# A change to a kernel

A Trainium2 kernel in raw Bass. Each change is traced through the code before it is run; then its result is given, and at the end why.

## The inputs

From the reference program:

~~~python
D_MODEL = 1024
BATCH = 1
SEQ = 1024
DEPTH = 1
DEC_BATCH = 1
DEC_SEQ = 32
PAST_LEN = 1024
CHUNK = 64
D_MIX = D_MODEL
D_RET = D_MIX // 2
H_RET = 4
DK_RET = D_RET // H_RET
DV_RET = DK_RET
D_CONV = D_MIX - D_RET
CONV_W = 3
D_IN = 4 * D_RET + 3 * D_CONV
ROPE_THETA = 10000.0
RMS_EPS = 1e-6
PEER_HEADS = 8
N_KEYS = 128
N_EXPERTS = N_KEYS * N_KEYS
PEER_TOPK = 16
D_KEY = 256
D_KEY_HALF = D_KEY // 2
PEER_BLOCK = 256
kernel_name = "hybrid_retention_shortconv_peer_stream_step"
_drawn_inputs = setup_inputs
def setup_inputs(seed: int = 0) -> dict:
    key = jax.random.key(seed)
    ks = jax.random.split(key, 16)
    nrm = jax.random.normal
    f32 = jnp.float32
    return {
        "x_prompt": nrm(ks[0], (BATCH, SEQ, D_MODEL), f32),
        "x_sample": nrm(ks[1], (DEC_BATCH, DEC_SEQ, D_MODEL), f32),
        "state_ret": nrm(ks[2], (DEPTH, DEC_BATCH, H_RET, DK_RET, DV_RET), f32),
        "state_conv": nrm(ks[3], (DEPTH, DEC_BATCH, CONV_W - 1, D_CONV), f32),
        "norm_mix_g": 1.0 + 0.02 * nrm(ks[4], (DEPTH, D_MODEL), f32),
        "w_in": nrm(ks[5], (DEPTH, D_MODEL, D_IN), f32) * D_MODEL ** -0.5,
        "conv_w": nrm(ks[6], (DEPTH, CONV_W, D_CONV), f32) * CONV_W ** -0.5,
        "w_out": nrm(ks[7], (DEPTH, D_MIX, D_MODEL), f32) * D_MIX ** -0.5,
        "norm_ffn_g": 1.0 + 0.02 * nrm(ks[8], (DEPTH, D_MODEL), f32),
        "peer_wq": nrm(ks[9], (DEPTH, D_MODEL, PEER_HEADS * D_KEY), f32) * D_MODEL ** -0.5,
        "peer_keys1": nrm(ks[10], (DEPTH, PEER_HEADS, N_KEYS, D_KEY_HALF), f32) * D_KEY_HALF ** -0.5,
        "peer_keys2": nrm(ks[11], (DEPTH, PEER_HEADS, N_KEYS, D_KEY_HALF), f32) * D_KEY_HALF ** -0.5,
        "peer_u": nrm(ks[12], (DEPTH, N_EXPERTS, D_MODEL), f32) * D_MODEL ** -0.5,
        "peer_v": nrm(ks[13], (DEPTH, N_EXPERTS, D_MODEL), f32) * PEER_HEADS ** -0.5,
        "norm_final_g": 1.0 + 0.02 * nrm(ks[14], (D_MODEL,), f32),
    }
def setup_inputs(seed=0):
    import zlib
    import numpy as np
    out = dict(_drawn_inputs(seed))
    spreads = {}
    factors = {'norm_ffn_g': 2.89, 'norm_final_g': 2.874}
    for name, (base, spread) in spreads.items():
        noise = np.random.default_rng([zlib.crc32(name.encode()), seed]).standard_normal(out[name].shape)
        drawn = base * np.exp(spread * noise) if base else spread * noise
        out[name] = __import__('jax').numpy.asarray(drawn.astype(out[name].dtype))
    for name, factor in factors.items():
        out[name] = (out[name] * factor).astype(out[name].dtype)
    return out
~~~

## The kernel

This version passes the check below. Parts that the changes do not touch are left out, as marked.

~~~python
from contextlib import ExitStack
import concourse.bass as bass
from concourse import mybir
F32 = mybir.dt.float32
I32 = mybir.dt.int32
U32 = mybir.dt.uint32
ALU = mybir.AluOpType
ACT = mybir.ActivationFunctionType
AX_X = mybir.AxisListType.X
P = 128
D = 1024
KC = D // P
# ... lines 13 to 15 left out
TILES = SEQ // P
SAMPLE = TILES
H = 4
RET = H * P
CH = (D - RET) // P
# ... lines 21 to 31 left out
CONV_UNITS = 3 * CH
EPS = 1e-6
LOWEST = -3.0e38
GROUPS = [(0, 1), (2, 3, 4), (5, 6, 7, SAMPLE)]
# ... lines 36 to 55 left out
def group_of(t):
    return [j for j, tiles in enumerate(GROUPS) if t in tiles][0]
def width(j):
    return sum(rows_of(t) for t in GROUPS[j])
def column(t):
    return P * (t - GROUPS[group_of(t)][0])
def place(t):
    return GROUPS[group_of(t)].index(t)
def first_use_at(j):
    return FIRST_USE[j]
def conv_at(j):
    return first_use_at(j) + RET_EVERY[j] * RET_UNITS * (1 if j == 0 else len(GROUPS[j])) + 5 * (j == 1)
def mix_at(t):
    return 5 if t == 1 else MIX_AT[group_of(t)] + MIX_EVERY * place(t)
def out_at(t):
    j = group_of(t)
    after = mix_at(SAMPLE) + 22 + 10 * place(t) if j == 2 else mix_at(t) + 22
    return max(after, conv_at(j) + CONV_EVERY[j] * CONV_UNITS + 2 + 10 * place(t))
def x_turn_at(t):
    if t < 2:
        return first_use_at(0) - 4 + 16 * t
    return {2: 44, 3: 47, 4: 50}.get(t, first_use_at(2) - 7 + 4 * place(t))
def x_root_at(t):
    return x_turn_at(t) - 3 if t < 2 else x1_root_at(1) if group_of(t) == 1 else x_turn_at(GROUPS[2][0]) - 3
def x1_root_at(t):
    return {1: out_at(1) + 11, 2: mix_at(4) + 16, 3: out_at(4) + 10, 5: out_at(6) + 10, 7: out_at(SAMPLE) + 10}.get(t, out_at(t) + 10)
def end_of(t):
    return min((t + 1) * STEPS, TOTAL)
# ... lines 84 to 90 stand in the diff
    return sum(out_at(u) <= end_of(t) for u in range(TILES + 1))
def sums_before_out(t):
    return sum(end_of(u) < out_at(t) for u in range(TILES + 1))
TURNS = [(x_turn_at(t), t, "x") for t in range(TILES + 1)]
TURNS += [(33, 0, "xn"), (out_at(1) + 14, 1, "xn")]
for j in range(1, len(GROUPS)):
    TURNS += [(out_at(GROUPS[j][-1]) + 12 + 3 * place(t), t, "xn") for t in GROUPS[j]]
TURNS.sort()
def x_turn(t):
    return [x[1:] for x in TURNS].index((t, "x"))
def last_turn_at(j):
# ... lines 102 to 105 left out
for j in range(1, len(GROUPS)):
    PASSES += [(j, h, GROUPS[j], last_turn_at(j) + 5 + PASS_EVERY * h, 2, 0) for h in range(PH)]
# ... lines 108 to 113 left out
def score(h, t):
    return SCORES.index((h, t))
# ... lines 116 to 135 left out
def pick(h, t):
    return CHOICES.index((h, t))
def prompt(h, t):
    return PROMPT.index((h, t))
# ... lines 140 to 147 left out
def turns_before(slot):
    return sum(x[0] < slot for x in TURNS)
def channels_of(j):
    return [(0, c) for c in range(CH)] + [(1, c) for c in (2, 3, 0, 1)] if j == 0 else [(None, c) for c in range(CH)]
def uses_of(j):
    out = []
    for u in range(RET_UNITS):
        if j == 0:
            out.append(("ret", u, 0, first_use_at(0) + RET_EVERY[0] * u))
            out.append(("ret", u, 1, SECOND_RET[u]))
            continue
        for i, t in enumerate(GROUPS[j]):
            out.append(("ret", u, t, first_use_at(j) + RET_EVERY[j] * (u * len(GROUPS[j]) + i)))
# ... lines 161 to 167 left out
USES = [uses_of(j) for j in range(len(GROUPS))]
USES_BEFORE = [sum(len(u) for u in USES[:j]) for j in range(len(GROUPS) + 1)]
def use_at(j, kind, unit, t=None):
    return [x[:3] for x in USES[j]].index((kind, unit, t))
# ... lines 172 to 197 left out
STREAM = sorted(
    [(USES[j][use_at(j, "ret", u, GROUPS[j][0])][3], 0, "ret", j, u) for j in range(1, len(GROUPS)) for u in range(RET_UNITS)]
    + [(USES[j][use_at(j, "ChB"[2 * i % 3], 2 * i)][3], 0, "conv", j, i) for j in range(1, len(GROUPS)) for i in range(CONV_UNITS // 2)]
    + [(USES[0][use_at(0, "ChB"[2 * i % 3], 2 * i, 0)][3], 0, "conv", 0, (0, i)) for i in range(CONV_UNITS // 2)]
    + [(USES[0][use_at(0, "ChB"[2 * i % 3], 2 * i, 1)][3], 0, "conv", 0, (1, i)) for i in range(CONV_UNITS // 4)]
    + [(out_at(GROUPS[1][0]) + KEPT, 0, "wout", 1, 0)]
    + [(out_at(GROUPS[j][0]) + KEPT + 2, 0, "wout", j, 1) for j in range(1, len(GROUPS))]
# ... lines 205 to 233 left out
def layer_kernel(nc, xT, x, w_ret, w_conv, w_out, wq, keysT, uv, g_mix, g_ffn, g_fin, conv_par,
                 ret_state, cos_sin, decay_p, decay_s, edge_p, edge_s, block_decay, ident, sel, iota,
                 y, out_ret_p, out_ret_s, out_conv_p, out_conv_s):
    with ExitStack() as ctx:
        def sb(name, shape, dt=F32):
            return ctx.enter_context(nc.sbuf_tensor(name, shape, dt))
        def sem(name):
            return ctx.enter_context(nc.semaphore(name))
        wide = max(width(j) for j in range(len(GROUPS)))
        ring = sb("ring", [P, RING, 2 * D])
# ... lines 244 to 248 left out
        conv_out = sb("conv_out", [P, CH, wide])
# ... lines 250 to 266 left out
        x1 = sb("x1", [P, 3, D])
# ... lines 268 to 284 left out
        par = sb("par", [P, CH, 5])
        new_tail = sb("new_tail", [P, CH, 2, 2])
# ... lines 287 to 315 left out
        def qk_of(t):
            return qkvg[:, t % 3, 0:2 * RET] if t < SAMPLE else x1[:, 2, :]
        def vg_of(t):
            return qkvg[:, t % 3, 2 * RET:] if t < SAMPLE else x1[:, 0, :]
        def squares_of(t):
            return vg_of(3) if t in GROUPS[1] else vg_of(t) if t < SAMPLE else vg_of(7)
        def k_dec_of(t):
            return qk_of(t)[:, 0:RET].rearrange("p (h c) -> p h c", h=H)
        def decayed_of(t):
            return qk_of(t)[:, RET:].rearrange("p (h c) -> p h c", h=H)
        def gatedT_of(t):
            return vg_of(t)[:, RET:].rearrange("p (h c) -> p h c", h=H) if t < SAMPLE else gatedT_s[:, :, :]
        def x1_of(t):
            return x1[:, t % 3, :] if t < SAMPLE else vg_of(5)
        def turned_of(t):
            return xn[:, t, :] if t < 2 else qk_of(t) if t < SAMPLE else vg_of(6)
        def scores_of(t, h):
            if t not in LATER:
                return scores[:, :, :]
            if t == 6:
                return qk_of(5 + h // 4)[:, h % 4 * 2 * NK:(h % 4 + 1) * 2 * NK].rearrange("p (s k) -> p s k", s=2)
            at = qkvg[:, 1, :] if t == SAMPLE else turn
            return at[:, h * 2 * NK:(h + 1) * 2 * NK].rearrange("p (s k) -> p s k", s=2)
        last_ret = [g_fin_sb[:, :], x1[:, 2, :]]
        third_wq = [[g_fin_sb[:, :]], [gate[:, 2:5, :], idx[:, 2:5, :].bitcast(F32), cs_sb[:, :, :]]]
        fourth_wq = [[state_s[:, :, :], spare[:, :], xn_in[:, 3 * D:]],
                     [conv_out[:, :, 2 * P:3 * P], conv_tmp[:, 0, P:3 * P], conv_tmp[:, 1, P + 4:3 * P + 4]]]
        parked = [qkvg[:, 2, 0:D], qkvg[:, 2, D:], xn_in[:, KC * width(0):KC * width(0) + D], xn[:, 1, :]]
        FIRST_PARTS = [(0, D // 2), (D // 2, 3 * D // 4), (3 * D // 4, D)]
        def cs_of(t):
            return state_s[:, 0:2, :] if t == 1 else cs_sb[:, :, :]
# ... lines 347 to 355 stand in the diff
        x1_ps = ctx.enter_context(nc.psum_tensor("x1_ps", [P, D], F32))
        tp = ctx.enter_context(nc.psum_tensor("tp", [P, 2, 512], F32))
        mm = ctx.enter_context(nc.psum_tensor("mm", [P, 2, 512], F32))
        def bank_of(j, q):
            b = bank_index(j, q)
            if b == 5:
                return mm[:, 0, :]
            if b > 2:
                return x1_ps[:, (b - 3) * 512:(b - 2) * 512]
            return expert_sum[:, (b - 1) * 512:b * 512] if b else mm[:, 1, :]
        def pass_width(n):
# ... lines 367 to 382 left out
        def xnT_of_first():
            return qk_of(0).rearrange("p (k c) -> p k c", k=KC)
# ... lines 385 to 389 left out
            return xnT_of_group(j)[:, :, at:at + pass_width(n)]
        consts_in, w_out_in, keys_in, par_in, g_mix_in = (sem("consts_in"), sem("w_out_in"), sem("keys_in"),
                                                          sem("par_in"), sem("g_mix_in"))
        ident_in, g_ffn_in, g_fin_in = sem("ident_in"), sem("g_ffn_in"), sem("g_fin_in")
        eps_set, root_table = sem("eps_set"), sem("root_table")
        state_set, warmed = sem("state_set"), sem("warmed")
        x1_part, first_squared, xn_part = sem("x1_part"), sem("first_squared"), sem("xn_part")
        ret_half_in = sem("ret_half_in")
        first_turned, first_copied = sem("first_turned"), sem("first_copied")
        best_first, first_row, first_hat_ready = sem("best_first"), sem("first_row"), sem("first_hat_ready")
        first_keyed, first_read, chosen_first = sem("first_keyed"), sem("first_read"), sem("chosen_first")
# ... lines 401 to 406 stand in the diff
        ret_in = [sem(f"ret_in{u}") for u in range(RING)]
        stream_in = [sem(f"stream_in{b}") for b in range(BUFFERS)]
        x_in = [sem(f"x_in{t}") for t in range(TILES + 1)]
        cs_in, cs_second_in = sem("cs_in"), sem("cs_second_in")
        state_in = sem("state_in")
        state_out = sem("state_out")
        tails_ready, tails_out = sem("tails_ready"), sem("tails_out")
        x_squared, x_rooted, x_scaled = sem("x_squared"), sem("x_rooted"), sem("x_scaled")
        projected, act_took, dve_took = sem("projected"), sem("act_took"), sem("dve_took")
        TAKEN = dict(act=act_took, dve=dve_took)
        silu_done, rotated, qkT_ready, qkT_copied = (sem("silu_done"), sem("rotated"), sem("qkT_ready"),
                                                     sem("qkT_copied"))
        scores_ready, decayed_ready, ret_ready = sem("scores_ready"), sem("decayed_ready"), sem("ret_ready")
        ret_squared, ret_rooted, gated = sem("ret_squared"), sem("ret_rooted"), sem("gated")
        tanh_done = sem("tanh_done")
        gatedT_ready, gatedT_copied = sem("gatedT_ready"), sem("gatedT_copied")
        wout_done, x1_ready, x1_squared, xn_ready = (sem("wout_done"), sem("x1_ready"), sem("x1_squared"),
                                                     sem("xn_ready"))
        xnT_ready, xnT_copied = sem("xnT_ready"), sem("xnT_copied")
# ... lines 426 to 429 left out
        xn_placed = sem("xn_placed")
# ... lines 431 to 435 left out
        sum_started, sum_copied, sum_back = sem("sum_started"), sem("sum_copied"), sem("sum_back")
# ... lines 437 to 442 left out
        def wait(eng, s, value):
            if value > 0:
                eng.wait_ge(s, value)
# ... lines 446 to 456 left out
        def x_loaded(eng, t):
            if residual_stays(t):
                residual_in(eng, t)
            else:
                eng.wait_ge(x_ahead_in[t], 16)
        def y_stored(eng, t):
            eng.wait_ge(y_out[t % 3], 16 * (t // 3 + (QUADS if t == SAMPLE else 1)))
        def store_quarter(eng, q):
            eng.dma_start(y[SEQ:TOK, q * QW:(q + 1) * QW],
# ... lines 466 to 470 left out
        def _(sp):
            def load_first():
                yield FIRST
                sp.dma_start(x1[:, 0, :], x[0:P, :]).then_inc(x_in[0], 16)
                for i in range(2):
                    sp.dma_start(ring[:, 0, i * D:(i + 1) * D], w_ret[0][:, i * D:(i + 1) * D]).then_inc(ret_in[0] if i else ret_half_in, 16)
                for u in range(1, RING):
                    sp.dma_start(ring[:, u, :], w_ret[u]).then_inc(ret_in[u], 16)
                    if u == 3:
                        sp.dma_start(x1[:, 1, :], x[P:2 * P, :]).then_inc(x_in[1], 16)
                        sp.dma_start(cs_sb[:, :, :], cos_sin[0:P, :, :]).then_inc(cs_in, 16)
                        for dst, src in CONSTS:
                            sp.dma_start(dst, src).then_inc(consts_in, 16)
                        sp.dma_start(par[:, :, :], conv_par).then_inc(par_in, 16)
                for i in range(2):
                    sp.dma_start(last_ret[i], w_ret[RING][:, i * D:(i + 1) * D]).then_inc(last_ret_in, 16)
            def load_x_ahead(t):
                n, j = rows_of(t), group_of(t)
                yield mix_at(1) + 20 if t == 4 else first_use_at(j) - (22 if t < 5 else 32)
                if residual_stays(t):
# ... lines 491 to 496 stand in the diff
                    sp.wait_ge(gated, 2)
                else:
                    sp.wait_ge(x1_ready, GROUPS[j][0])
                    sp.wait_ge(xnT_copied, 2 * turns_before(first_use_at(j) - 32))
                if t == SAMPLE:
                    sp.wait_ge(sum_started, 3)
                    sp.wait_ge(xn_placed, 1)
                sp.dma_start(x_of(t)[0:n, :], x[t * P:t * P + n, :]).then_inc(x_ahead_in[t], 16)
            def used(i):
                kind, j, n = STREAM[i][2:]
                if kind == "wq":
                    return pass_end(j) - 1, queried, 2 * (j + 1)
                if kind == "wout":
                    return out_at(GROUPS[j][-1]) + KC, wout_done, GROUPS[j][-1] + 3
                if kind == "ret":
                    q = use_at(j, "ret", n, GROUPS[j][-1])
                elif j == 0:
# ... lines 514 to 518 left out
            def load_stream():
                for i, (_, _, kind, j, n) in enumerate(STREAM):
# ... lines 521 to 529 left out
                    elif kind == "wout":
                        sp.dma_start(dst.rearrange("p (k n) -> p k n", k=2),
                                     w_out[:, KEPT + 2 * n:KEPT + 2 * n + 2, :]).then_inc(landed_in, 16)
                    elif kind == "conv":
# ... lines 534 to 551 left out
            def load_consts():
# ... lines 553 to 572 left out
                sp.wait_ge(projected, use_at(0, "ret", RING, 1) + 1)
                load_pieces(third_wq[0], wq[4], third_wq_in)
                yield mix_at(1) + 3
                sp.wait_ge(rotated, 2)
                load_pieces(fourth_wq[0][:1], wq[6][:, 0:H, :], fourth_wq_in)
                yield pass_end(pass_of(2, 1))
                sp.wait_ge(queried, queried_for(2, 1))
                sp.dma_start(g_fin_sb[:, :], g_fin).then_inc(g_fin_in, 16)
                yield STEPS
                sp.wait_ge(queried, queried_for(3, 1))
                sp.dma_start(state_s[:, :, :], ret_state).then_inc(state_in, 16)
# ... lines 584 to 601 stand in the diff
                    return
                n, r = rows_of(t), place(t)
                yield mix_at(t) - (16 if r else 10)
                sp.wait_ge(rotated, t)
                if t == 2:
                    sp.wait_ge(queried, queried_for(2, 1))
                sp.dma_start(cs_sb[0:n, :, :], cos_sin[t * P:t * P + n, :, :]).then_inc(cs_in, 16)
            def load_last():
                yield QUADS_AT
                sp.wait_ge(queried, 2 * len(PASSES))
                sp.dma_start(sel_sb, sel).then_inc(sel_in, 16)
# ... lines 613 to 625 left out
            def store_states():
                j = len(GROUPS) - 1
                yield out_at(SAMPLE)
                sp.wait_ge(tails_ready, 2 * CH)
                sp.dma_start(out_conv_p, new_tail[:, :, 0, :]).then_inc(tails_out, 16)
                sp.dma_start(out_conv_s, new_tail[:, :, 1, :]).then_inc(tails_out, 16)
                yield mix_at(SAMPLE) + 20
                sp.wait_ge(gated, TILES + 1)
# ... lines 634 to 646 left out
        def _(pool):
            pool.dma_start(g_mix_sb[:, :], g_mix).then_inc(g_mix_in, 16)
            for g in range(TOTAL):
# ... lines 650 to 653 left out
                elif g == 0:
                    pool.wait_ge(best_first, 1)
                elif g == 1:
                    pool.wait_ge(chosen_first, 1)
                elif k % TOPK == (TOPK // 2 if t == 0 and k < TOPK else 0):
# ... lines 659 to 667 left out
        def _(act):
# ... lines 669 to 671 left out
            def norm(t):
                n, r = rows_of(t), t
                root = 10 + place(t)
                yield x_root_at(t) - (0 if t < 2 else 3 - place(t) if t < 5 else 9 - 2 * place(t))
                x_loaded(act, t)
                wait(act, x1_ready, (0, 1, GROUPS[2][0])[group_of(t)])
                if r == 0:
                    act.wait_ge(root_table, 1)
                else:
                    wait(act, x_scaled, 2 * GROUPS[group_of(t)][0])
                act.activation(squares_of(t)[0:n, :], x_of(t)[0:n, :], ACT.Square,
                               accum_out=stat[0:n, root:root + 1]).then_inc(x_squared, 1)
                yield x_root_at(t)
# ... lines 685 to 690 stand in the diff
                        continue
                    yield slot + taken_after(j, q)
                    act.wait_ge(projected, USES_BEFORE[j] + q + 1)
                    bank = bank_of(j, q)
                    if kind == "C":
                        before = [p for p in range(q) if USES[j][p][0] == "B"]
                        if j == 1 and unit == 0:
                            act.wait_ge(queried, queried_for(3, 1))
                        if before:
                            act.wait_ge(dve_took, taken(j, before[-1])[1])
                        elif j > 1:
                            act.wait_ge(keyed, scores_before(slot) - 1)
                        w = width(j) if j else P
                        act.activation(gate_c[:, 0:w], bank[:, 0:w], ACT.Copy).then_inc(act_took, 1)
                        continue
                    n, at = rows_of(t), (unit % 4) * UNIT
                    if unit in (0, 4):
                        wait(act, x1_ready, GROUPS[j][0])
                        if t == SAMPLE and unit:
                            act.wait_ge(sum_started, 4)
                            act.wait_ge(xn_placed, 2)
                    dst = qk_of(t) if unit < 4 else vg_of(t)
                    if t == 0:
                        act.wait_ge(x_scaled, 1)
                        act.activation(dst[:, at:at + UNIT], bank[:, 0:UNIT], ACT.Copy,
                                       scale=first_rstd).then_inc(act_took, 1)
                        continue
                    act.activation(dst[0:n, at:at + UNIT], bank[0:n, 0:UNIT], ACT.Copy).then_inc(act_took, 1)
            def retention(t):
                n, r, j = rows_of(t), t, group_of(t)
                at = mix_at(t)
                yield at
                act.wait_ge(act_took, taken(j, use_at(j, "ret", RET_UNITS - 1, t))[1])
                if scores_before(at):
                    act.wait_ge(first_keyed, 2)
                    wait(act, keyed, scores_before(at) - 1)
                act.activation(qT[0:n, :], vg_of(t)[0:n, RET:], ACT.Tanh, scale=0.5).then_inc(tanh_done, 1)
                yield at + 5
                for i in range(2):
                    act.wait_ge(qkT_ready, 2 * r + i + 1)
                    act.activation(qkT[:, i * H:(i + 1) * H, 0:n],
                                   tp[:, i, :].rearrange("p (h c) -> p h c", h=H)[:, :, 0:n],
                                   ACT.Copy).then_inc(qkT_copied, 1)
# ... lines 734 to 739 left out
                act.activation(gatedT_of(t)[:, :, 0:n], mm[:, 0, :].rearrange("p (h c) -> p h c", h=H)[:, :, 0:n],
                               ACT.Copy).then_inc(gatedT_copied, 1)
            def out(t):
# ... lines 743 to 745 left out
                if r == 0:
# ... lines 747 to 749 left out
                    act.activation(junk, x1_of(t)[:, 0:half], ACT.Square,
# ... lines 751 to 757 left out
                    act.activation(junk, x1_of(t)[:, half:], ACT.Square,
# ... lines 759 to 765 left out
                act.activation(turned_of(t)[0:n, :], x1_of(t)[0:n, :], ACT.Square,
# ... lines 767 to 771 left out
            def turn_round(c):
# ... lines 773 to 777 left out
                for i in range(2):
                    yield slot + 2 + i
                    act.wait_ge(xnT_ready, 2 * c + i + 1)
                    act.activation(dst[:, i * 4:(i + 1) * 4, :],
                                   tp[:, i, :].rearrange("p (h c) -> p h c", h=4)[:, :, 0:n],
                                   ACT.Copy).then_inc(xnT_copied, 1)
            def first_turn():
                yield out_at(0) + 11
                for i, (a, b) in enumerate(FIRST_PARTS):
                    act.wait_ge(first_turned, i + 1)
                    act.activation(qk_of(0)[:, a:b], first_turn_bank(i), ACT.Copy).then_inc(first_copied, 1)
            def queries():
                for m, (j, h, tiles, *_) in enumerate(PASSES):
                    yield copy_at(m)
                    act.wait_ge(silu_done, sum(mix_at(t) < copy_at(m) for t in range(TILES + 1)))
                    w = pass_width(m)
                    if m == 0:
                        for s in range(2):
                            act.wait_ge(queried, s + 1)
                            act.activation(queryT(m, s), query_bank(m, s), ACT.Copy).then_inc(query_copied, 1)
                        continue
                    act.wait_ge(queried, 2 * (m + 1))
                    act.wait_ge(first_keyed, 2)
                    wait(act, keyed, score(h, tiles[0]) - 1)
                    if w <= 2 * P:
                        act.activation(qT[:, :].rearrange("p (s c) -> p s c", s=2)[:, :, 0:w],
                                       mm[:, PASSES[m][5], :].rearrange("p (s c) -> p s c", s=2)[:, :, 0:w],
                                       ACT.Copy).then_inc(query_copied, 1)
                    else:
                        for s in range(2):
                            act.activation(queryT(m, s), query_bank(m, s), ACT.Copy).then_inc(query_copied, 1)
            def score_copies():
                for c, (h, t) in enumerate(SCORES):
                    if c == 0:
                        continue
                    n = rows_of(t)
                    yield scores_at(h, t)
                    act.wait_ge(keyed, c)
                    if t not in LATER:
                        wait(act, scores_read, prompt(h, t))
                    scored = tp[0:n, c % 2, 0:2 * NK].rearrange("p (s k) -> p s k", s=2)
                    if PASSES[pass_of(h, t)][2] == (0,):
                        act.wait_ge(first_rooted, 1)
                        act.activation(scores_of(t, h), scored, ACT.Copy, scale=stat[:, 5:6]).then_inc(keyed_copied, 1)
                        continue
                    act.activation(scores_of(t, h)[0:n, :, :], scored, ACT.Copy).then_inc(keyed_copied, 1)
            def exponentials():
                for t, first, last in GATES:
                    n = rows_of(t)
                    yield choose_at(last, t) + (5 if (t, last) == (0, 3) else 6)
                    act.wait_ge(exp_in, pick(last, t) + 1)
                    g = gate[0:n, t % 5, first * TOPK:(last + 1) * TOPK]
                    if (t, last) == (0, 0):
                        act.wait_ge(first_rooted, 1)
                        act.activation(g, g, ACT.Exp, scale=stat[:, 5:6]).then_inc(exp_done, 1)
                        continue
                    act.activation(g, g, ACT.Exp).then_inc(exp_done, 1)
            def quads():
                yield QUADS_AT
                y_stored(act, 6)
                act.wait_ge(xn_ready, SAMPLE + 1)
                for q in range(QUADS):
                    act.activation(xn[q * DEC:(q + 1) * DEC, SAMPLE % 2, :], turned_of(SAMPLE)[0:DEC, :],
                                   ACT.Copy).then_inc(quads_xn, 1)
            def finish(t):
                n = rows_of(t)
                yield end_of(t)
                if t == SAMPLE:
                    act.activation(stat[:, 8:9], eps_sb[:, :], ACT.Sqrt).then_inc(last_table, 1)
                    yield end_of(t) + 3
                    act.wait_ge(last_table, 1)
                    act.wait_ge(slot_free, end_of(t))
# ... lines 850 to 858 left out
                act.wait_ge(slot_free, end_of(t))
                act.activation(sum_T[t][:, :, :], expert_sum[:, :].rearrange("p (k t) -> p k t", k=KC),
                               ACT.Copy).then_inc(sum_copied, 1)
                yield end_of(t) + 3
                act.wait_ge(sum_back, t + 1)
                act.activation(xn[0:n, t % 2, :], x1_ps[0:n, :], ACT.Square,
                               accum_out=stat[0:n, 6:7]).then_inc(sum_squared, 1)
                yield sum_root_at(t)
                act.wait_ge(sum_squared, 2 * t + 1)
                act.activation(stat[0:n, 6:7], stat[0:n, 6:7], ACT.Sqrt, bias=eps_sb[0:n, :],
                               scale=1.0 / D).then_inc(sum_squared, 1)
            programs = started(*[finish(t) for t in range(TILES + 1)],
# ... lines 871 to 877 stand in the diff
                act.activation(sel_gate[:, k % 2, :], sel_sb, ACT.Copy,
                               scale=gate[:, QUADS_IN, k:k + 1]).then_inc(weighed, 1)
            for g in range(TOTAL):
                t, k = tile_of(g)
                d = dots[:, g % RING:g % RING + 1]
                if t == SAMPLE and k == 0:
                    act.wait_ge(quads_gate, QUADS)
                    act.wait_ge(sel_in, 16 * (2 * QUADS + 1))
                    act.wait_ge(last_zeroed, 2)
                    selected(0)
                act.wait_ge(dotted, g + 1)
                act.activation(d, d, ACT.Gelu_apprx_tanh).then_inc(gelu_done, 1)
                if t == SAMPLE:
# ... lines 891 to 894 left out
                    act.activation(spread[:, k % 3, 96:P], sel_gate[:, k % 2, :], ACT.Copy,
# ... lines 896 to 904 left out
                act.activation(w, d, ACT.Copy,
# ... lines 906 to 908 left out
                act.activation(v, v, ACT.Copy, scale=w).then_inc(scaled, 1)
# ... lines 910 to 913 left out
        def _(pe):
# ... lines 915 to 927 left out
            def projection(j):
                xnj = xn_of_group(j)
                w = width(j)
                for q, (kind, unit, t, slot) in enumerate(USES[j]):
# ... lines 932 to 936 left out
                    elif j:
# ... lines 938 to 940 left out
                        pe.wait_ge(query_copied, copied(max(m for m, p in enumerate(PASSES) if p[3] < first_use_at(j)
                                                            and (p[5] == 1 or pass_width(m) > 2 * P))))
                    if before is None and j and bank_index(j, q) in (3, 4):
                        pe.wait_ge(x1_ready, GROUPS[j][0])
                        if j == 2:
                            pe.wait_ge(y_ready, GROUPS[1][0] + 1)
                    bank = bank_of(j, q)
                    if kind == "ret":
                        if t == GROUPS[j][0] or j == 0:
# ... lines 950 to 955 left out
                        for k in range(KC):
                            yield slot + (ret_step(slot, k) if j == 0 and t else k // 3)
                            if k in (0, KC // 2):
                                pe.wait_ge(xnT_copied, 2 * x_turn(t) + 1 + k // (KC // 2))
# ... lines 960 to 963 left out
                    else:
                        if j == 0:
                            pe.wait_ge(xnT_copied, 2 * x_turn(t) + 2)
# ... lines 967 to 971 left out
                        else:
                            if unit == 0:
                                pe.wait_ge(xnT_copied, 2 * x_turn(GROUPS[j][-1]) + 2)
# ... lines 975 to 984 left out
            def retention(t):
                n, r, j = rows_of(t), t, group_of(t)
                at = mix_at(t)
# ... lines 988 to 991 left out
                wait(pe, xnT_copied, 2 * turns_before(at))
# ... lines 993 to 998 left out
                if t == GROUPS[2][0]:
                    pe.wait_ge(act_took, taken(j, use_at(j, "ret", RET_UNITS - 1, SAMPLE))[1])
                pe.wait_ge(qkT_copied, 2 * r + 2)
                wait(pe, query_copied, copies_before(at))
# ... lines 1003 to 1018 left out
                pe.wait_ge(gated, r + 1)
# ... lines 1020 to 1028 left out
            def out(t):
                n, r, j = rows_of(t), t, group_of(t)
                at = out_at(t)
                for k in range(KC):
                    yield at + k
                    if k == 0:
                        pe.wait_ge(gatedT_copied, r + 1)
                        pe.wait_ge(dve_took, taken_all(j)[1])
                        wait(pe, x1_ready, r)
                        wait(pe, y_ready, sums_before_out(t))
                    lhsT = gatedT_of(t)[:, k, 0:n] if k < H else conv_out[:, k - H, column(t):column(t) + n]
# ... lines 1040 to 1042 left out
                ins.then_inc(wout_done, 1)
            def first_out():
                weight = turn[:, :].rearrange("p (b k n) -> p b k n", b=2, k=KC)
                def part(i):
                    a, b = FIRST_PARTS[i]
                    for k in range(KC):
                        if i == 0 and k == H:
                            pe.wait_ge(dve_took, taken(0, use_at(0, "B", CONV_UNITS - 1, 0))[1])
                        lhsT = gatedT_of(0)[:, k, :] if k < H else conv_out[:, k - H, 0:P]
                        ins = pe.matmul(first_out_bank(i), lhsT, w_out_of(0, k)[:, a:b],
                                        start=(k == 0), stop=(k == KC - 1))
                    ins.then_inc(wout_done, 1)
# ... lines 1055 to 1083 left out
            def turn_round(c):
                slot, t, of = TURNS[c]
                n = rows_of(t)
                src = x1_of(0) if c == 0 else x_hat_of(t) if of == "x" else turned_of(t)
# ... lines 1088 to 1092 left out
                wait(pe, xnT_copied, 2 * c)
                scores_left_tp(scores_before(slot))
                retained = [t0 for t0 in range(TILES + 1) if mix_at(t0) + 15 <= slot]
                if retained:
                    pe.wait_ge(ret_squared, max(retained) + 1)
                for i in range(2):
                    yield slot + i
                    if c == 0:
                        pe.wait_ge(x_in[0], 16)
                    elif of == "x":
# ... lines 1103 to 1115 left out
            def queries():
                for m, (j, h, tiles, slot, pace, _) in enumerate(PASSES):
                    if m == 0:
                        continue
                    yield slot
                    pe.wait_ge(xnT_copied, 2 * turns_before(slot))
                    pe.wait_ge(query_copied, copied(m - 1))
                    if j == 0 and m in (2, 3):
                        by_act, by_dve = taken_at(0)
                        pe.wait_ge(act_took, by_act)
                        pe.wait_ge(dve_took, by_dve)
                    if pass_width(m) > 2 * P:
                        by_act, by_dve = taken_all(j)
                        pe.wait_ge(act_took, by_act)
                        pe.wait_ge(dve_took, by_dve)
                    if m in ON_CHIP and h > 1:
                        pe.wait_ge(*((third_wq_in, 16 * 4) if h == 2 else (fourth_wq_in, 16 * 6)))
                        weight = [chunks_of(pieces) for pieces in (third_wq if h == 2 else fourth_wq)]
                    else:
                        item = item_in("wq", m, h)
                        weight = [chunks_of([item[:, s * D:(s + 1) * D]]) for s in range(2)]
                    for s in range(2):
                        for k in range(KC):
                            yield slot + (KC * s + k) // pace
                            ins = pe.matmul(query_bank(m, s), weight[s][k], xnT_of_pass(m)[:, k, :],
                                            start=(k == 0), stop=(k == KC - 1))
                        ins.then_inc(queried, 1)
            def scores_left_tp(n):
                if n:
                    pe.wait_ge(first_read, 2)
                wait(pe, keyed_copied, n - 1)
            def scoring():
                for c, (h, t) in enumerate(SCORES):
                    n, m = rows_of(t), pass_of(h, t)
                    yield keys_at(h, t)
                    if c == 0:
                        pe.wait_ge(keys_in, 16)
                        pe.wait_ge(xnT_copied, 2 * turns_before(keys_at(h, t)))
# ... lines 1154 to 1159 left out
                    pe.wait_ge(xnT_copied, 2 * turns_before(keys_at(h, t)))
                    scores_left_tp(max(c - 1, 1))
                    retained = [t0 for t0 in range(TILES + 1) if mix_at(t0) + 15 <= keys_at(h, t)]
# ... lines 1163 to 1175 left out
            def back(t):
                yield end_of(t) + 1
# ... lines 1178 to 1184 left out
                if t == 0:
                    pe.wait_ge(act_took, taken(1, use_at(1, "ret", RET_UNITS - 1, GROUPS[1][-1]))[1])
# ... lines 1187 to 1189 left out
                wait(pe, y_ready, t)
# ... lines 1191 to 1199 left out
            def rstd_row():
                yield first_use_at(0) + 2 * RET_EVERY[0] - 1
                pe.wait_ge(x_scaled, 2)
                pe.matmul(x1_ps[:, 0:P], ones, rstd_diag, start=True, stop=True).then_inc(first_row, 1)
            programs = started(warm_up(), rstd_row(), *[back(t) for t in range(TILES + 1)],
                               *[projection(j) for j in range(len(GROUPS))],
                               *[retention(t) for t in range(TILES + 1)],
                               first_out(), *[out(t) for t in range(1, TILES + 1)],
                               *[turn_round(c) for c in range(len(TURNS))], queries(), scoring())
            for slot in range(FIRST, 0):
                advance(programs, slot)
            for g in range(TOTAL):
                advance(programs, g)
                t, k = tile_of(g)
                if k == 0:
# ... lines 1215 to 1220 left out
                    if t < SAMPLE:
                        wait(pe, sum_copied, t)
                    if t == SAMPLE:
# ... lines 1224 to 1226 left out
                        spread_sum(spread[:, 3, :], DEC, x1_of(t), True, False).then_inc(sum_started, 1)
                    for c in range(KC if t < SAMPLE else 0):
                        ins = pe.matmul(expert_sum[:, c * P:c * P + n], x1_of(t)[0:n, c * P:(c + 1) * P],
                                        ident_sb[0:n, 0:n], is_transpose=True, start=(c % 4 == 0), stop=False,
                                        skip_group_check=True)
                    if t < SAMPLE:
                        ins.then_inc(sum_started, 1)
# ... lines 1234 to 1237 left out
                for c in range(KC):
                    ins = pe.matmul(expert_sum[:, c * P:(c + 1) * P], ring[:, g % RING, D + c * P:D + (c + 1) * P],
                                    ident_sb[:, :], is_transpose=True, start=False, stop=(g + 1 == end_of(t)),
# ... lines 1241 to 1245 left out
        def _(dve):
# ... lines 1247 to 1255 left out
            def norm(t):
                n, r, j, c = rows_of(t), t, group_of(t), x_turn(t)
                yield x_turn_at(t) - 1
                if r == 0:
                    op(dve.memset(ones, 1.0))
                    for i in range(2):
# ... lines 1262 to 1264 left out
                        dve.tensor_tensor(xn_of_group(0)[:, i * 4:(i + 1) * 4, 0:P],
                                          tp[:, i, :].rearrange("p (h c) -> p h c", h=4),
                                          bc(g_mix_sb[:, i * 4:(i + 1) * 4], 2, P), ALU.mult).then_inc(xnT_copied, 1)
                    dve.wait_ge(x_rooted, 1)
                    dve.reciprocal(first_rstd, stat[:, 10:11]).then_inc(x_scaled, 1)
                    dve.wait_ge(x_scaled, 1)
                    dve.wait_ge(ident_in, 16)
                    settle()
                    dve.tensor_scalar(rstd_diag, ident_sb[:, :], first_rstd, None, ALU.mult).then_inc(x_scaled, 1)
                    yield first_use_at(0) + 2 * RET_EVERY[0]
                    dve.wait_ge(first_row, 1)
                    dve.wait_ge(xnT_copied, 2)
                    dve.tensor_tensor(first_hat, xn_of_group(0)[:, :, 0:P], bc(x1_ps[:, 0:P], 1, KC),
                                      ALU.mult).then_inc(first_hat_ready, 1)
                    return
# ... lines 1280 to 1285 stand in the diff
                                      ALU.mult).then_inc(x_scaled, 1)
                for i in range(2):
                    yield x_turn_at(t) + 2 + i
                    wait(dve, projected, USES_BEFORE[j])
                    if j > 1:
                        dve.wait_ge(queried, 2 * passes_before(first_use_at(j)))
                    dve.wait_ge(xnT_ready, 2 * c + i + 1)
                    dve.tensor_tensor(xn_of_group(j)[:, i * 4:(i + 1) * 4, column(t):column(t) + n],
                                      tp[:, i, :].rearrange("p (h c) -> p h c", h=4)[:, :, 0:n],
                                      bc(g_mix_sb[:, i * 4:(i + 1) * 4], 2, n), ALU.mult).then_inc(xnT_copied, 1)
            def conv(j):
                for t, c in channels_of(j):
                    w, sample = width(j) if j else P, SAMPLE in GROUPS[j]
                    first = P * (t or 0)
                    prompt = w - DEC * sample
                    length = prompt + (2 + DEC) * sample
                    pieces = [(0, prompt, 0), (prompt, w, 2)] if sample else [(0, w, 0)]
                    qc, qh, qb = (use_at(j, kind, 3 * c + i, t) for i, kind in enumerate("ChB"))
                    behind = 4 if t != 1 else 1
                    yield USES[j][qh][3] + behind
                    if j == 0 and c == 0:
# ... lines 1307 to 1312 stand in the diff
                        op(dve.tensor_copy(taps[:, prompt + 2:prompt + 4], par[:, c, 3:5]))
                    dve.wait_ge(projected, USES_BEFORE[j] + qh + 1)
                    dve.wait_ge(act_took, taken(j, qc)[1])
                    for a, b, shift in pieces:
                        ins = dve.tensor_tensor(taps[:, 2 + a + shift:2 + b + shift], bank_of(j, qh)[:, a:b],
                                                gate_c[:, a:b], ALU.mult)
                        if b < w:
                            op(ins)
                    ins.then_inc(dve_took, 1)
                    settle()
                    dve.wait_ge(dve_took, taken(j, qh)[1])
# ... lines 1324 to 1340 left out
                    for a, b, shift in pieces:
                        ins = dve.tensor_tensor(conv_out[:, c, first + a:first + b], bank_of(j, qb)[:, a:b],
# ... lines 1343 to 1346 left out
            def retention(t):
                n, r, j = rows_of(t), t, group_of(t)
                at = mix_at(t)
# ... lines 1350 to 1353 left out
                qk = qk_of(t)[0:n].rearrange("p (g c) -> p g c", g=2 * H)
# ... lines 1355 to 1364 left out
                wait(dve, queried, 2 * passes_before(at))
                wait(dve, gatedT_ready, r)
# ... lines 1367 to 1410 left out
                dve.scalar_tensor_tensor(o, o, 0.5, g.rearrange("p (h c) -> p h c", h=H),
                                         ALU.mult, ALU.mult).then_inc(gated, 1)
            def out(t):
# ... lines 1414 to 1416 left out
                if r == 0:
                    x1t = x1_of(t)
                    for i, (a, b) in enumerate(FIRST_PARTS):
                        cols = slice(a, b)
                        dve.wait_ge(wout_done, i + 1)
# ... lines 1422 to 1435 left out
                dve.wait_ge(wout_done, r + 3)
                residual_in(dve, t)
                x1t = x1_of(t)[0:n, :]
# ... lines 1439 to 1446 left out
            def place_xn(t):
                yield end_of(t - 1) - 6
                y_stored(dve, t - 2)
                root = 14 + t
                dve.scalar_tensor_tensor(xn[:, t % 2, :], x1_of(t), stat[:, root:root + 1], g_ffn_sb[:, :],
                                         ALU.mult, ALU.mult).then_inc(xn_placed, 1)
# ... lines 1453 to 1541 left out
            def choices():
                for h, t in CHOICES[1:]:
# ... lines 1544 to 1561 left out
                        if (h, t) == (0, GROUPS[1][0]):
# ... lines 1563 to 1592 left out
            def quads():
                yield QUADS_AT
                dve.wait_ge(queried, 2 * len(PASSES))
                dve.memset(spread[:, :, 0:96], 0.0).then_inc(last_zeroed, 1)
                dve.memset(spread[:, :, P:], 0.0).then_inc(last_zeroed, 1)
                steps = STEPS // QUADS
                dve.wait_ge(chosen, PH * (TILES + 1))
                dve.wait_ge(gate_ready, len(GATES))
                for q in range(QUADS):
                    rows, cols = slice(q * DEC, (q + 1) * DEC), slice(q * steps, (q + 1) * steps)
                    dve.tensor_copy(idx[rows, QUADS_IN, 0:steps], idx[0:DEC, SAMPLE % 5, cols]).then_inc(quads_idx, 1)
                    dve.tensor_copy(gate[rows, QUADS_IN, 0:steps], gate[0:DEC, SAMPLE % 5, cols]).then_inc(quads_gate, 1)
# ... lines 1605 to 1620 left out
            programs = started(*[finish(t) for t in range(TILES + 1)], *[place_xn(t) for t in range(2, TILES)],
                               *[norm(t) for t in range(TILES + 1)], *[conv(j) for j in range(len(GROUPS))],
                               *[stage(t) for t in range(TILES + 1) for stage in (retention, out)],
                               first_choice(), choices(), gates(), quads())
            for slot in range(FIRST, 0):
                advance(programs, slot)
            for g in range(TOTAL):
                t, k = tile_of(g)
                if k == 0:
                    if t == SAMPLE:
                        dve.wait_ge(quads_xn, QUADS)
                    elif t < 2:
                        dve.wait_ge(xn_ready, t + 1)
                    else:
                        dve.wait_ge(xn_placed, t - 1)
# ... lines 1636 to 1642 left out
_OUTS = [("y", (TOK, D)), ("ret_p", (P, H, P)), ("ret_s", (P, H, P)), ("conv_p", (P, CH, 2)), ("conv_s", (P, CH, 2))]
# ... lines 1644 to 1666 left out
def kernel(x_prompt, x_sample, state_ret, state_conv, norm_mix_g, w_in, conv_w, w_out, norm_ffn_g, peer_wq,
# ... lines 1668 to 1676 left out
    b_c_h = by_chunk[:, :, 4 * RET:].reshape(KC, P, 3, CH, P)[:, :, [1, 2, 0]]
    w_conv = b_c_h.transpose(3, 2, 1, 0, 4).reshape(3 * CH, P, KC * P)
    keys = np.stack([a(peer_keys1)[0], a(peer_keys2)[0]], 1).reshape(BLK, NK, P)
    def by_channel(v):
        return v.reshape(-1, CH, P).transpose(2, 1, 0)
# ... lines 1682 to 1708 left out
    def conv(v):
        return v.transpose(2, 1, 0).reshape(1, 1, 2, CH * P)
    return (y[None, :SEQ], y[None, SEQ:], ret(r["out_ret_p"]), conv(r["out_conv_p"]),
            ret(r["out_ret_s"]), conv(r["out_conv_s"]))
~~~

## The check

Each version is built for the chip and then run in the instruction-level simulator with its race detector on. The run must end, and the outputs must be finite and agree with the reference within bounds. A version can fail by a data race, a semaphore race, a deadlock, NaN or inf, wrong values, a read of memory that it has not written, or a refusal by the build. The simulator fills memory that was never written with NaN and refuses most reads of bytes that still belong to an earlier tile.

## Change 1, to the kernel above

~~~diff
--- before.py
+++ after.py
@@ -84,7 +84,9 @@
 def sum_root_at(t):
     return {0: mix_at(2) + 16}.get(t, end_of(t) + 3)
 def residual_stays(t):
-    return t < 4
+    return t < 4 or t == GROUPS[2][0]
+ASIDE = (4, 6)
+ASIDE_AT = x_turn_at(4) - 7
 def sums_before_x1(t):
     return t - 2
 def outs_before_back(t):
@@ -347,9 +349,16 @@
         def x_hat_of(t):
             return qk_of(t)
         def x_of(t):
-            return x1_of(t) if residual_stays(t) else qk_of(t)
+            return x1_of(t) if residual_stays(t) else aside_of(t) if t == 6 else qk_of(t)
+        def aside_of(t):
+            if t == 6:
+                return conv_out[:, :, :].rearrange("p c n -> p (c n)")[:, 0:D]
+            return conv_out[:, :, 0:2 * P]
         def residual_in(eng, t):
-            eng.wait_ge(x_in[t], 16)
+            if t in ASIDE:
+                eng.wait_ge(x_moved, ASIDE.index(t) + 1)
+            else:
+                eng.wait_ge(x_in[t], 16)
         def state_of(t):
             return state_p if t < SAMPLE else state_s
         expert_sum = ctx.enter_context(nc.psum_tensor("expert_sum", [P, D], F32))
@@ -401,6 +410,7 @@
         first_rooted = sem("first_rooted")
         last_table, last_sum = sem("last_table"), sem("last_sum")
         sel_in, last_zeroed = sem("sel_in"), sem("last_zeroed")
+        x_aside, x_moved = sem("x_aside"), sem("x_moved")
         x_ahead_in = {t: sem(f"x_ahead_in{t}") for t in range(4, TILES + 1)}
         last_ret_in, early_in = sem("last_ret_in"), sem("early_in")
         third_wq_in, fourth_wq_in = sem("third_wq_in"), sem("fourth_wq_in")
@@ -491,6 +501,8 @@
                     if t == 2:
                         sp.wait_ge(projected, use_at(0, "ret", RING, 1) + 1)
                     wait(sp, sum_started, sums_before_x1(t))
+                    if t == GROUPS[2][0]:
+                        sp.wait_ge(xn_placed, t - 4)
                     sp.dma_start(x1_of(t), x[t * P:(t + 1) * P, :]).then_inc(x_in[t], 16)
                     return
                 if t == 4:
@@ -584,18 +596,15 @@
             def load_x(t):
                 n = rows_of(t)
                 rows = slice(t * P, t * P + n)
-                if residual_stays(t):
+                if residual_stays(t) or t in ASIDE:
                     return
                 if t == SAMPLE:
                     yield out_at(5) + KC + 2
                     sp.wait_ge(wout_done, 5 + 3)
-                elif t in (4, 7):
+                else:
                     yield end_of(t - 4) + 2
                     sp.wait_ge(sum_started, sums_before_x1(t))
-                    wait(sp, xn_placed, t - 4)
-                else:
-                    yield mix_at(SAMPLE) + 20
-                    sp.wait_ge(gated, SAMPLE + 1)
+                    sp.wait_ge(xn_placed, t - 4)
                 sp.dma_start(x1_of(t)[0:n, :], x[rows, :]).then_inc(x_in[t], 16)
             def load_cs(t):
                 if t < 2:
@@ -685,6 +694,20 @@
                 act.wait_ge(x_squared, r + 1)
                 act.activation(stat[0:n, root:root + 1], stat[0:n, root:root + 1], ACT.Sqrt, bias=eps_sb[0:n, :],
                                scale=1.0 / D).then_inc(x_rooted, 1)
+            def set_aside():
+                yield ASIDE_AT
+                act.wait_ge(wout_done, 4)
+                act.activation(aside_of(4), x_of(4).rearrange("p (c n) -> p c n", c=CH), ACT.Copy).then_inc(x_aside, 1)
+            def move(t):
+                yield end_of(t - 4) + 3
+                act.wait_ge(sum_started, sums_before_x1(t))
+                wait(act, xn_placed, t - 4)
+                if t == 4:
+                    act.wait_ge(x_aside, 1)
+                    act.activation(x1_of(t).rearrange("p (c n) -> p c n", c=CH), aside_of(t),
+                                   ACT.Copy).then_inc(x_moved, 1)
+                else:
+                    act.activation(x1_of(t), aside_of(t), ACT.Copy).then_inc(x_moved, 1)
             def projection(j):
                 for q, (kind, unit, t, slot) in enumerate(USES[j]):
                     if kind not in ("ret", "C"):
@@ -871,7 +894,8 @@
                                *[norm(t) for t in range(TILES + 1)], *[projection(j) for j in range(len(GROUPS))],
                                *[stage(t) for t in range(TILES + 1) for stage in (retention, out)],
                                *[turn_round(c) for c in range(len(TURNS))],
-                               first_turn(), queries(), score_copies(), exponentials(), quads())
+                               first_turn(), set_aside(), *[move(t) for t in ASIDE],
+                               queries(), score_copies(), exponentials(), quads())
             for slot in range(FIRST, 0):
                 advance(programs, slot)
             def selected(k):
@@ -1280,6 +1304,10 @@
                 dve.wait_ge(x_rooted, r + 1)
                 op(dve.reciprocal(stat[0:n, 9:10], stat[0:n, 10 + place(t):11 + place(t)]))
                 settle()
+                if t == 4:
+                    dve.wait_ge(x_aside, 1)
+                if t in (GROUPS[2][0], 6):
+                    dve.wait_ge(xnT_copied, 2 * turns_before(first_use_at(j) - 32))
                 for i in range(2):
                     cols = slice(i * D // 2, (i + 1) * D // 2)
                     dve.tensor_scalar(x_hat_of(t)[0:n, cols], x_of(t)[0:n, cols], stat[0:n, 9:10], None,
@@ -1307,6 +1335,8 @@
                         dve.wait_ge(par_in, 16)
                     if j == 1 and c == 0:
                         dve.wait_ge(queried, queried_for(3, 1))
+                    if j and c == 0:
+                        dve.wait_ge(x_moved, j)
                     settle()
                     op(dve.tensor_copy(taps[:, 0:2], new_tail[:, c, 0, :]))
                     if sample:
~~~

### Trace

1. The diff, hunk by hunk.
 - `residual_stays` becomes true for t=5, since `GROUPS[2][0]` is 5. `ASIDE = (4, 6)` and `ASIDE_AT = x_turn_at(4) - 7`, which is 50 - 7 = 43.
 - `x_of(6)` becomes a flat 1024-column view of `conv_out`. `x_of(5)` becomes `x1_of(5)`. `residual_in` waits on `x_moved` for 4 and 6.
 - Two semaphores, `x_aside` and `x_moved`, are added.
 - `load_x_ahead(5)` takes the staying branch with a wait on `xn_placed` >= 1.
 - `load_x` returns for 4, 5 and 6. Its `gated` branch is removed.
 - ACT gains `set_aside` and `move(t)`, and the program list gains both.
 - DVE `norm` gains waits on `x_aside` (t=4) and `xnT_copied` (t=5, 6).
 - DVE `conv` gains a wait on `x_moved` >= j at channel 0 of groups 1 and 2.

2. `set_aside` for tile 4. It copies `qk_of(4)` into `conv_out[:, :, 0:256]`, 4 x 256 = 1024 elements, matching the source viewed as `c n` with CH=4. Does anything still read those columns? `first_out` reads columns 0:128 and `out(1)` reads 128:256. Their increments are three parts plus one, so `act.wait_ge(wout_done, 4)` covers both. `fourth_wq` lies in columns 2P:3P, which is disjoint. The source load is waited for by ACT in `norm(4)` through `x_ahead_in[4]`, at slot `out_at(1) + 10`. The constants behind `out_at(1)` are left out, so whether that comes before slot 43 is not decided here.

3. Overwrite of `qk_of(4)`: `x_hat_of(4)` is written there by DVE in place. The added `dve.wait_ge(x_aside, 1)` orders the scaling after ACT's copy. That closes.

4. `move(4)` at `end_of(0) + 3`. It waits on `sum_started` >= 2 and writes `x1[:, 1, :]`, the slot of tile 1. Tile 1's sum start transposes `x1_of(1)` and makes the second increment, so the read by PE is finished. The `xn_placed` wait has value 0 and is skipped; `place_xn` exists only from t=2.

5. Could the `x_moved` wait in `conv(1)` deadlock? DVE waits at slot `USES[1][qh][3] + 4`; ACT reaches `move(4)` at `end_of(0) + 3`. ACT also waits on `dotted` for every g, which DVE issues after the programs of the slots before g. If the conv slot were earlier than the move slot, they would lock. `FIRST_USE`, `RET_EVERY` and `STEPS` are left out. What is printed is that `conv_at(1)` follows 24 retention uses plus 5, and that `back(0)` at `end_of(0) + 1` requires the last of these uses to be taken. The numbers stay open.

6. Tile 6's load into `conv_out`. The flat range 0:1024 over a row of 416 (128 x 3 + 32) covers channels 0 and 1 and 192 columns of channel 2. `sp.wait_ge(x1_ready, 5)` stands before the DMA, so `out(4)` has read the group 1 convolution results. The group 2 writes of `conv_out` wait on `x_moved` >= 2, after ACT's read in `move(6)`. This use closes.

7. Tile 5. `x1_of(5)` is `x1[:, 5 % 3, :]`, i.e. `x1[:, 2, :]`. Who else owns those bytes? The printed line says `qk_of(t)` for SAMPLE is `x1[:, 2, :]`, and the diff leaves it alone. `residual_stays(8)` is false and 8 is not 6, so `x_of(8)` is still `qk_of(8)`, the same bytes on partitions 0 to 31.

8. Both loads on SP yield the same slot, `first_use_at(2) - 32`:
 - Tile 5 waits on `sum_started` >= 3 and `xn_placed` >= 1, then `sp.dma_start(x1_of(t), ...)` writes partitions 0..127 and raises `x_in[5]`.
 - SAMPLE waits on `x1_ready` >= 5, `xnT_copied`, `sum_started` >= 3 and `xn_placed` >= 1, then writes partitions 0..31 and raises `x_ahead_in[8]`.
 
 Neither waits on the other's completion semaphore. Is the queue enough? The Trainium skill's DMA page says two DMAs through the same engine are not ordered, and that only the completion semaphore orders them. So two writes to the same 32 x 1024 floats are unordered.

9. The reader makes a second unordered pair. ACT's `norm(5)` runs `x_loaded`, which for a staying tile waits only on `x_in[5]`, then takes Square of all 128 rows of `x1[:, 2, :]`. The SAMPLE DMA signals `x_ahead_in[8]`, for which `norm(5)` has no wait, and SP does not hold that DMA until tile 5 has been read. DVE's `norm(5)` reads the same rows for the scaling; its added `xnT_copied` wait counts earlier turns and says nothing about this DMA.

10. Was this formerly safe? The removed branch loaded tile 5 at `mix_at(SAMPLE) + 20` after `sp.wait_ge(gated, SAMPLE + 1)`, once SAMPLE's retention was done with `x1[:, 2, :]`. The waits on `sum_started` 3 and `xn_placed` 1 in the SAMPLE load protect the old tile 2 contents only. No printed line replaces the removed ordering.

11. Values, supposing the DMAs happened to land in a lucky order. SAMPLE's normalized rows and then its projected q and k are written to `qk_of(SAMPLE)[0:32]` by DVE and ACT. `out(5)` runs no earlier than `mix_at(SAMPLE) + 22`, and adds `x1_of(5)` as the residual. Rows 0..31 of tile 5 would hold SAMPLE's data, giving wrong finite output as well.

12. Tile 6 has the same owner problem. `x1_of(6)` is `x1[:, 0, :]`, equal to `vg_of(SAMPLE)`. `move(6)` waits on `sum_started` 4 and `xn_placed` 2, while the SAMPLE projection on ACT writes units 4 to 7 there behind the same two waits. Whichever comes first, SAMPLE's v and g or tile 6's residual loses 32 rows, as the old `gated` wait is gone here too.

13. New operands: the ACT copies read and write SBUF fp32 and partition counts are 128, so they are legal. The new semaphores add no data space.

14. Weighing. The lock of step 5 depends on constants not printed. The overlap on `x1[:, 2, 0:1024]`, partitions 0..31, rests wholly on printed lines and exists on every schedule: two unordered DMA writes, plus ACT's Square against the SAMPLE DMA. The wrong residuals of steps 11 and 12 come later. The forecast is that the race detector stops the version on a data race.

Verdict before the run: it fails with a data race (chance of passing: 3 in 100).

### Result

The version failed with a data race.

~~~text
RaceCondition: Single-core race (core 0)
WRITE(x1) without proper synchronization with prior op WRITE(x1) that updates x_in5 to 16, but this WRITE only waited on x_in5 >= 0. Both are SDMA packets (numbered per (queue, engine) ring, over the whole run, in the order their producers registered them): prior is packets on HWDGE queue of SP (qSPDynamicHW) engines 0,1,2,3,4,5,6,7,8,9,10,11,12,13,14,15 (#89 on engine 0); current is packets on HWDGE queue of SP (qSPDynamicHW) engines 0,1,2,3,4,5,6,7,8,9,10,11,12,13,14,15 (#92 on engine 0): the two DMAs spray these bytes over their engines differently (or the simulator does not know which engi [cut]
Prior Instruction I-196 :  SP DMACopy wait:S[xn_placed]>=1 out=[dt.float32@x1_set+2048:[[3072, 128], [1, 1024]]] in=[dt.float32@in_x_set+655360:[[1024, 128], [1, 1024]]] queue=qSPDynamicHW mode=Copy oob_is_err=True cce_op=AluOpType.bypass single_packet=False ant_dge_precooked=True  update:S[x_in5]+=16
Current Instruction I-207 :  SP DMACopy wait:S[xn_placed]>=1 out=[dt.float32@x1_set+2048:[[3072, 32], [1, 1024]]] in=[dt.float32@in_x_set+1048576:[[1024, 32], [1, 1024]]] queue=qSPDynamicHW mode=Copy oob_is_err=True cce_op=AluOpType.bypass single_packet=False ant_dge_precooked=True  update:S[x_ahead_in8]+=16
  Fi
~~~

## Why change 1 failed

Another version passed the same check. Against the failing version (the hunks that bear on the fault; 5 others are left out):

~~~diff
--- before.py
+++ after.py
@@ -84,8 +84,7 @@
 def sum_root_at(t):
     return {0: mix_at(2) + 16}.get(t, end_of(t) + 3)
 def residual_stays(t):
-    return t < 4 or t == GROUPS[2][0]
-ASIDE = (4, 6)
+    return t < 4
 ASIDE_AT = x_turn_at(4) - 7
 def sums_before_x1(t):
     return t - 2
@@ -349,14 +348,11 @@
         def x_hat_of(t):
             return qk_of(t)
         def x_of(t):
-            return x1_of(t) if residual_stays(t) else aside_of(t) if t == 6 else qk_of(t)
-        def aside_of(t):
-            if t == 6:
-                return conv_out[:, :, :].rearrange("p c n -> p (c n)")[:, 0:D]
-            return conv_out[:, :, 0:2 * P]
+            return x1_of(t) if residual_stays(t) else qk_of(t)
+        x4_aside = conv_out[:, :, 0:2 * P]
         def residual_in(eng, t):
-            if t in ASIDE:
-                eng.wait_ge(x_moved, ASIDE.index(t) + 1)
+            if t == 4:
+                eng.wait_ge(x4_moved, 1)
             else:
                 eng.wait_ge(x_in[t], 16)
         def state_of(t):
@@ -501,8 +497,6 @@
                     if t == 2:
                         sp.wait_ge(projected, use_at(0, "ret", RING, 1) + 1)
                     wait(sp, sum_started, sums_before_x1(t))
-                    if t == GROUPS[2][0]:
-                        sp.wait_ge(xn_placed, t - 4)
                     sp.dma_start(x1_of(t), x[t * P:(t + 1) * P, :]).then_inc(x_in[t], 16)
                     return
                 if t == 4:
@@ -596,15 +590,18 @@
             def load_x(t):
                 n = rows_of(t)
                 rows = slice(t * P, t * P + n)
-                if residual_stays(t) or t in ASIDE:
+                if residual_stays(t) or t == 4:
                     return
                 if t == SAMPLE:
                     yield out_at(5) + KC + 2
                     sp.wait_ge(wout_done, 5 + 3)
-                else:
+                elif t == 7:
                     yield end_of(t - 4) + 2
                     sp.wait_ge(sum_started, sums_before_x1(t))
-                    sp.wait_ge(xn_placed, t - 4)
+                    wait(sp, xn_placed, t - 4)
+                else:
+                    yield mix_at(SAMPLE) + 20
+                    sp.wait_ge(gated, SAMPLE + 1)
                 sp.dma_start(x1_of(t)[0:n, :], x[rows, :]).then_inc(x_in[t], 16)
             def load_cs(t):
                 if t < 2:
~~~

Tile 5's residual now shares live bytes with SAMPLE's input. `residual_stays(5)` being true makes `x_of(5)` equal `x1[:, 2, :]`, while `qk_of(SAMPLE)` is also `x1[:, 2, :]`. Both loads are issued by SP from slot `first_use_at(2) - 32`.

The message names this pair: I-196 reads x at element 655360 = 5 * 128 * 1024 into 128 partitions and raises `x_in5`; I-207 reads at 1048576 = 1024 * 1024 into 32 partitions and raises `x_ahead_in8`. I-207 waits on `x1_ready`, `xnT_copied`, `sum_started` and `xn_placed`, none of which follows I-196's completion, so the checker finds `x_in5 >= 0`. The rule is in the skill's DMA page: DMAs from one engine are not ordered, and only the full completion semaphore says that data has landed.

The repair cures it. `return t < 4` sends tile 5's early copy back to `qk_of(5)`, and `load_x` again fills `x1_of(5)` at `mix_at(SAMPLE) + 20` after `sp.wait_ge(gated, SAMPLE + 1)`, as the original kernel did.

A chip would be harmed: either write may land last, and even in a lucky order SAMPLE's q and k replace rows 0 to 31 of the residual before `out(5)` (not run).

The trace in hindsight. Step 8 decided it, with the pair and semaphores that the message names; step 10 names the removed `gated` wait. Steps 9 and 11 follow from the code but were not run, as the first report ended the run.

The second fault, in step 12, stands in the code: `x1_of(6)` and `vg_of(SAMPLE)` are both `x1[:, 0, :]`. The passing version lacks it, because `load_x(6)` again waits on `gated`.

Steps 2 and 5 stopped at left-out constants.

To carry over. When a change loads a tile into its final buffer earlier, list every other name for those bytes and check that the old load's wait on their last user survives; two DMAs issued by one engine that write the same bytes need the first one known complete (for instance by a wait on its completion semaphore) between them.
